# A change to a kernel

A Trainium2 kernel in Tile. Each change is traced through the code before it is run; then its result is given, and at the end why.

## The inputs

From the reference program:

~~~python
D_MODEL = 1024
BATCH = 1
SEQ = 256
DEPTH = 2
F32 = jnp.float32
CTX_LEN = 256
GRID_W = 64
N_EVEN = (DEPTH + 1) // 2
N_ODD = DEPTH // 2
N_MOD = 6
NORM_EPS = 1e-6
ML_HEADS = 4
ML_DH = 128
ML_W = ML_HEADS * ML_DH
ML_CHUNK = 64
AT_HEADS = 8
AT_KV = 2
AT_G = AT_HEADS // AT_KV
AT_DH = 64
AT_W = AT_HEADS * AT_DH
AT_KVW = AT_KV * AT_DH
Q_BLOCK = 128
ROPE_THETA = 10000.0
ROPE_NF = AT_DH // 4
EV_SPLITS = (ML_W, 2 * ML_W, 3 * ML_W, 4 * ML_W, 4 * ML_W + 4 * ML_HEADS,
             4 * ML_W + 4 * ML_HEADS + AT_W, 4 * ML_W + 4 * ML_HEADS + AT_W + AT_KVW)
EV_IN = 4 * ML_W + 4 * ML_HEADS + AT_W + 2 * AT_KVW
EV_MIX = ML_W + AT_W
S5_W = 512
S5_GSIZE = 16
S5_GROUPS = S5_W // S5_GSIZE
S5_N = 64
S5_CHUNK = 128
SSD_HEADS = 8
SSD_P = 64
SSD_W = SSD_HEADS * SSD_P
SSD_G = 2
SSD_N = 128
SSD_CONV = 3
SSD_CHUNK = 128
SSD_CONV_CH = SSD_W + 2 * SSD_G * SSD_N
OD_SPLITS = (S5_W, S5_W + SSD_W, S5_W + SSD_W + SSD_CONV_CH)
OD_MIX = S5_W + SSD_W
MOE_GROUPS = 4
~~~

The reference program's inputs, by name, type and shape:

~~~text
x: float32 [1, 256, 1024]
c: float32 [1, 1024]
ctx: float32 [1, 256, 1024]
c_ctx: float32 [1024]
ada_w: float32 [2, 1024, 6144]
ada_b: float32 [2, 6144]
norm_mix: float32 [2, 1024]
norm_ffn: float32 [2, 1024]
ev_w_in: float32 [1, 1024, 2832]
ev_w_out: float32 [1, 1024, 1024]
ml_gate_b: float32 [1, 16]
ml_norm: float32 [1, 512]
at_q_norm: float32 [1, 64]
at_k_norm: float32 [1, 64]
od_w_in: float32 [1, 1024, 2064]
od_w_out: float32 [1, 1024, 1024]
s5_a_re: float32 [1, 2, 32, 64]
s5_a_im: float32 [1, 2, 32, 64]
s5_log_dt: float32 [1, 2, 32]
s5_b_re: float32 [1, 2, 32, 64, 16]
s5_b_im: float32 [1, 2, 32, 64, 16]
s5_c_re: float32 [1, 2, 32, 16, 64]
s5_c_im: float32 [1, 2, 32, 16, 64]
s5_d: float32 [1, 512]
s5_glu_w: float32 [1, 512, 512]
s5_glu_b: float32 [1, 512]
ssd_conv_w: float32 [1, 3, 1024]
ssd_conv_b: float32 [1, 1024]
ssd_dt_bias: float32 [1, 2, 8]
ssd_a_log: float32 [1, 2, 8]
ssd_d: float32 [1, 8]
ssd_norm: float32 [1, 512]
moe_gr_w: float32 [2, 1024, 4]
moe_gr_b: float32 [2, 4]
moe_er_w: float32 [2, 1024, 16]
moe_er_b: float32 [2, 16]
moe_w_gate: float32 [2, 16, 1024, 512]
moe_w_up: float32 [2, 16, 1024, 512]
moe_w_down: float32 [2, 16, 512, 1024]
~~~

## The kernel

This version passes the check below. Parts that the changes do not touch are left out, as marked.

~~~python
import math
from itertools import chain, cycle
from contextlib import ExitStack, contextmanager
import concourse.bass as bass
import concourse.tile as tile
from concourse import mybir
from concourse._compat import with_exitstack
from concourse.bass import ds
F32 = mybir.dt.float32
F32R = mybir.dt.float32r
BF = mybir.dt.bfloat16
I32 = mybir.dt.int32
# ... lines 13 to 18 left out
D = 1024
KD = 8
T = 512
NT = 4
EPS = 1e-6
NEG = -1.0e30
class Net:
    def __init__(self, ctx, tc, a):
# ... lines 27 to 29 left out
        self.const = ctx.enter_context(tc.tile_pool(name="const", bufs=1))
# ... lines 31 to 46 left out
    def t(self, tag, shape, dt=F32):
        p, sb = next(x for x in reversed(self.pools) if tag in x[1])
        if isinstance(sb[tag], str):
            return self.t(sb[tag], shape, dt)
        if not isinstance(sb[tag], int):
            return self.t(next(sb[tag]), shape, dt)
        return p.tile(list(shape), dt, name=self.nm(tag), tag=tag, bufs=sb[tag])
    def skip(self, tag, n):
        for _ in range(n):
            self.t(tag, [128, 1])
    def ps(self, shape=(128, 512), tag="ps", dt=F32):
        if isinstance(self.npb[tag], str):
            tag = self.npb[tag]
        return self.pp.tile(list(shape), dt, name=self.nm("ps"), tag=tag, bufs=self.npb[tag])
# ... lines 61 to 68 left out
    def rsqrt(self, out, v, scale=1.0):
# ... lines 70 to 83 left out
    def setup(self):
# ... lines 85 to 92 left out
        self.ident = c.tile([128, 128], F32, name="ident")
        nc.vector.tensor_scalar(self.ident, jp, 0.0, None, op0=ALU.is_equal)
# ... lines 95 to 101 left out
    def x(self, i):
        return self.xs[i // 2][:, i % 2, :]
# ... lines 104 to 120 left out
    def ada_a(self, l):
# ... lines 122 to 139 left out
        sc = self.const.tile([128, 2, KD], F32, name=self.nm("sc"), tag="scc", bufs=2)
# ... lines 141 to 175 left out
        for _ in range(n):
# ... lines 177 to 215 left out
                p = self.ps(tag=("ps", "a", "b")[kp % 3])
# ... lines 217 to 232 left out
    def h1T(self, out, xT, sh, sc, chunked=False):
# ... lines 234 to 253 left out
class Even(Net):
# ... lines 255 to 295 left out
    def tra(self, p, hT, w, c0, t0=0):
        for k in range(KD):
            self.mm3(p, [z[:, k, c0:c0 + 128] for z in w], self.hk(hT, k, slice(t0, T)), k == 0, k == KD - 1)
    def attn_prep(self, ax, i, qT, kT, va):
        nc = self.nc
        ss = self.sm.tile([128, 10], F32, name=self.nm("qss"), tag="qss")
        for c0, h0, h1 in ((16, 0, 8), (528, 8, 10)):
# ... lines 303 to 311 left out
        for j, (c0, nh) in enumerate(((16, 8), (528, 2))):
            src = ax[:, c0:c0 + 64 * nh]
            dst = self.t("s2", [128, 512])[:, :64 * nh]
# ... lines 315 to 415 left out
    def mlstm(self, cols, nM, qT, kT, v1, hh):
# ... lines 417 to 419 left out
        for h in range(ML_H):
            W = []
# ... lines 422 to 443 left out
            for sb in range(4):
# ... lines 445 to 447 left out
                for d in range(2):
                    w, offs, _ = W[d]
# ... lines 450 to 452 left out
            for tb in range(4):
                pn = self.ps([128, 2, 129], "b")
                for d in range(2):
                    w, _, where = W[d]
# ... lines 457 to 514 left out
        for j, dst in enumerate((qT, kT)):
# ... lines 516 to 550 left out
    def out_proj0(self, mix):
# ... lines 552 to 554 left out
        ws = []
# ... lines 556 to 578 left out
                p = self.ps([128, 256], ("ps", "a")[c4 % 2])
# ... lines 580 to 589 left out
    def layer0(self):
        with self.phase("E", dict(ps=2, a=2, b=2, o=1, d=1), wh=2, wl=2), self.sub("Eh", hT=4), \
# ... lines 592 to 600 left out
            xT = [self.t("m8", [128, 4, T]) for _ in range(2)]
# ... lines 602 to 621 left out
NE = 16
BESIDE = (1, 1, 1, 1, 1, 1, 2, 2, 3, 3, 4, 4, 6, 5, 0, 0)
class Moe(Even):
# ... lines 625 to 650 left out
    def moe_prep(self, l, nt, conds, hold):
# ... lines 652 to 664 left out
        for c in conds[::-1]:
# ... lines 666 to 673 left out
            for v in (2, 1):
                self.after(nc.sync.dma_start(t[:, 2 - v, :], self.md[l][c:c + 1, v * D:(v + 1) * D].to_broadcast([128, D])), *hold)
            self.As[c] = t[:, 0, :], t[:, 1, :]
        self.lg = self.const.tile([128, nt, 20], F32, name=self.nm("lg"), tag="lg", bufs=1)
    def moe_norm(self, l, j, i, chunk, ss, last):
# ... lines 679 to 685 left out
        xT = self.t("s2", [128, 2, 128])
        for k in range(2):
            self.after(nc.tensor.transpose(q[:, k, :], x[:, chunk * 256 + k * 128:chunk * 256 + k * 128 + 128], self.ident), self.lastM)
        nc.vector.tensor_copy(xT, q)
        for k in range(2):
            kk = 2 * chunk + k
            nc.tensor.matmul(p, xT[:, k, :], self.rwA[c][:, kk, :], start=(kk == 0), stop=(kk == KD - 1))
        f = slice(chunk * 256, chunk * 256 + 256)
        if last and l:
# ... lines 695 to 699 left out
        nc.vector.tensor_scalar(v[:, 1:2], v[:, 0:1], 1.0 / D, EPS, op0=ALU.mult, op1=ALU.add)
# ... lines 701 to 703 left out
        h = self.t("s4", [128, D]) if l == 0 else self.hN[:, j, :]
        if last and l:
            for f in (slice(0, 512), slice(512, 1024)):
                nc.vector.scalar_tensor_tensor(h[:, f], h[:, f], r, self.As[c][1][:, f], op0=ALU.mult, op1=ALU.add)
        elif last:
            nc.scalar.activation(h, x, AF.Copy, scale=r)
# ... lines 710 to 716 left out
    def route(self, lg, nt):
# ... lines 718 to 733 left out
        w = self.const.tile([128, 2, nt], F32, name=self.nm("wj"), tag="wj", bufs=1)
# ... lines 735 to 761 left out
    def ranks(self, nt, V=True):
# ... lines 763 to 775 left out
    def slots(self, nt, C, rnd, tag=""):
        nc, sm = self.nc, self.sm
        p = self.ps([C, 32], "tr")
        for j in range(2):
            for i in range(nt):
                o = sm.tile([128, C], BF, name=self.nm("oh"), tag="ohs", bufs=3)
                nc.vector.tensor_scalar(o, self.slot[:, :C], self.rank[j][:, i:i + 1], float(-C * rnd), op0=ALU.subtract, op1=ALU.is_equal)
# ... lines 783 to 797 left out
    def expert_w(self, l, e, eng=None):
        nc, a = self.nc, self.a
        eng, self.lastD = iter(eng or [nc.sync] * 6), []
        gu = [[self.t("w", [128, 4, 512]) for _ in range(2)] for _ in range(2)]
        wd = [self.t("w", [128, 2, D]) for _ in range(2)]
        for h in range(2):
            for t, nm in zip(gu, ("moe_w_gate", "moe_w_up")):
                self.lastD.append(next(eng).dma_start(t[h], a[nm][l, ds(e, 1)].rearrange("o (p h k) f -> p (o h) k f", h=2, k=4)[:, h]))
        for h in range(2):
            self.lastD.append(next(eng).dma_start(wd[h], a["moe_w_down"][l, ds(e, 1)].rearrange("o (h p k) f -> (o h) p k f", h=2, k=2)[h]))
        return (lambda k: gu[0][k // 4][:, k % 4, :], lambda k: gu[1][k // 4][:, k % 4, :], lambda h, k: wd[h][:, k, :])
    def gather(self, gi, C):
        nc = self.nc
        xg = self.t("xg", [C, D])
        self.lastG = nc.gpsimd.indirect_dma_start(out=xg, out_offset=None, in_=self.h2d[:, :],
                                                  in_offset=bass.IndirectOffsetOnAxis(ap=gi, axis=0))
        xv = xg.rearrange("q (d b) -> q b d", b=KD)
        xT = self.t("xT", [128, KD, C])
        for q in range(2):
            p = self.ps([128, 4, C], "x")
            for k in range(4):
                nc.tensor.transpose(p[:, k, :], xv[:, 4 * q + k, :], self.ident[:C, :C])
            if q:
                nc.scalar.copy(xT[:, 4:8, :], p)
            else:
                nc.vector.tensor_copy(xT[:, 0:4, :], p)
        return xT
    def expert_up(self, xT, ws, C, tag="s2", ps="gu"):
        nc = self.nc
        wg, wu, _ = ws
        P = self.ps(tag=ps)
        Q = self.ps([128, 256], ps) if C > 64 else None
        for k in range(KD):
            for j in range(4):
                self.up = nc.tensor.matmul(P[32 * j:32 * j + 32, :], xT[:, k, 32 * (j % 2):32 * (j % 2) + 32], (wg, wu)[j // 2](k),
                                           start=(k == 0), stop=(k == KD - 1))
            for j in range(4 if C > 64 else 0):
                nc.tensor.matmul(Q[32 * j:32 * j + 32, :], xT[:, k, 64:96], (wg, wu)[j // 2](k)[:, (j % 2) * 256:(j % 2) * 256 + 256],
                                 start=(k == 0), stop=(k == KD - 1))
        act = []
        for p, n in ((P, 512), (Q, 256))[:1 + (C > 64)]:
# ... lines 839 to 843 left out
    def expert_down(self, act, ws, si, C):
        nc, wd = self.nc, ws[2]
        tr = self.ps([128, 384], "tr")
        n1 = 384 if C > 64 else 256
        for n in range(4):
            h, kk = divmod(n, 2)
            nc.tensor.transpose(tr[:, n * 64:n * 64 + 64], act[0][:, h * 256 + kk:(h + 1) * 256:2], self.ident[0:64, 0:64])
        for kk in range(2 if C > 64 else 0):
            nc.tensor.transpose(tr[:, 256 + kk * 64:320 + kk * 64], act[1][:, kk::2], self.ident[0:64, 0:64])
        aT = self.t("aT", [128, 384])
        nc.vector.tensor_copy(aT[:, :n1], tr[:, :n1])
        O = self.ps(tag="o")
        O2 = self.ps([128, 256], "o") if C > 64 else None
        for n in range(4):
            h, kk = divmod(n, 2)
            for j in range(4):
                hf, b = divmod(j, 2)
                nc.tensor.matmul(O[32 * j:32 * j + 32, :], aT[:, n * 64 + 32 * b:n * 64 + 32 * b + 32], wd(h, kk)[:, hf * 512:hf * 512 + 512],
                                 start=(n == 0), stop=(n == 3))
            o = 256 + kk * 64 + 32 * h
            for c in range(4 if C > 64 else 0):
                nc.tensor.matmul(O2[32 * c:32 * c + 32, :], aT[:, o:o + 32], wd(h, kk)[:, c * 256:c * 256 + 256],
                                 start=(n == 0), stop=(n == 3))
        y = self.t("y2", [128, 512])
        nc.scalar.copy(y, O)
# ... lines 869 to 880 left out
    def overflow(self, l, tiles, C, ci, g=None):
        nc, nt = self.nc, len(tiles)
# ... lines 883 to 885 left out
        with self.tc.If(cnt > C):
            self.to_dram(l, nt)
            gt = self.dr.tile([NE, R, C], I32, name=self.nm("gt"))
            st = self.dr.tile([NE, R, 128, nb], I32, name=self.nm("st"))
# ... lines 890 to 894 left out
            with self.tc.For_i(0, NE) as e:
                ws = self.expert_w(l, e)
# ... lines 897 to 900 left out
                for r in range(R):
                    xT = self.gather(gi[:, r:r + 1], C)
                    self.scats = []
                    self.expert_down(self.expert_up(xT, ws, C, "xg", "gu" if l else "o"), ws, [si[:, r, b:b + 1] for b in range(nb)], C)
            self.combine(tiles, l, g)
        self.yd, self.scats = yd, []
    def to_dram(self, l, nt):
        nc = self.nc
        self.yd = self.dr.tile([2 * nt * 128, D], F32, name=self.nm("yd"))
        z = self.t("xg", [128, D])
        nc.gpsimd.memset(z, 0.0)
        if l:
            self.ranks(nt)
            self.h2d = self.dr.tile([nt * 128, D], F32, name=self.nm("h2d"))
        for j in range(nt):
            if l:
                nc.sync.dma_start(self.h2d[j * 128:(j + 1) * 128, :], self.hN[:, j, :])
            for k in range(2):
                nc.sync.dma_start(self.yd[j * 256 + 128 * k:j * 256 + 128 * k + 128, :], z)
    def last_rows(self, nt, C):
        nc, e = self.nc, NE - 1
        w = self.sm.tile([128, 2, nt], F32, name=self.nm("wl"), tag="wl", bufs=1)
        for j in range(2):
            nc.vector.tensor_mul(w[:, j, :], self.wj[:, j, :], self.OH[j][:, :, e])
        nc.vector.tensor_add(w[:, 0, :], w[:, 0, :], w[:, 1, :])
        S = self.t("s2", [128, 512])
        p, pw = self.ps([C, nt, 128], "tr"), self.ps([C, 1], "x")
        for i in range(nt):
            o = S[:, i * 128:i * 128 + C]
# ... lines 930 to 941 stand in the diff
            h, kk = divmod(n, 2)
            nc.tensor.transpose(tr[:, n * 64:n * 64 + 64], act[0][:, h * 256 + kk:(h + 1) * 256:2], self.ident[0:64, 0:64])
        for kk in range(2):
            nc.tensor.transpose(tr[:, 256 + kk * 64:320 + kk * 64], act[1][:, kk::2], self.ident[0:64, 0:64])
# ... lines 946 to 960 stand in the diff
            nc, nt, C, l, beside = self.nc, NT, 96, 0, self.odd_tables()
            ws = {0: self.expert_w(l, 0)}
            self.wj, ci = self.route(self.lg, nt)
            self.ranks(nt)
            gi, si = self.slots(nt, C, 0)
            self.scats = []
            ws[1] = self.expert_w(l, 1, [nc.sync] * 3 + [nc.gpsimd] * 3)
            pre = self.lastD[3:]
            xT, gs = [], []
            for e in range(2):
                xT.append(self.gather(gi[:, e:e + 1], C))
                gs.append(self.lastG)
            for d in pre:
                self.after(d, gs[1])
            self.gathered = gs[1]
            act = None
            for e in range(NE):
                if e + 2 < NE:
                    with self.tc.high_priority(offset=200):
                        xT.append(self.gather(gi[:, e + 2:e + 3], C))
                if e not in ws:
                    ws[e] = self.expert_w(l, e)
                if e:
                    self.expert_down(act, ws[e - 1], [si[:, b, e - 1:e] for b in range(2)], C)
                act = self.expert_up(xT[e], ws[e], C)
                if e == 14:
                    dst, sc = self.last_rows(nt, C)
                for _ in range(BESIDE[e]):
                    next(beside, None)
            for _ in beside:
                pass
            self.s5_cad()
            self.overflow(l, range(nt), C, ci)
            ys = [self.t("w", [128, 2, D]) for _ in range(6)]
            ys = ys[:2] + ys[4:]
            for j in range(nt):
                self.load_y([ys[j][:, k] for k in range(2)], j)
# ... lines 998 to 1041 stand in the diff
        for k in range(2):
            self.nc.sync.dma_start(y[k], self.yd[j * 256:(j + 1) * 256, :].rearrange("(p j) f -> p j f", j=2)[:, k])
    def combine(self, tiles, l, g=None):
        nc, w = self.nc, self.wj
        for j, i in enumerate(tiles):
            y = [self.t("xg", [128, D]) for _ in range(2)]
            self.load_y(y, j)
            r = 0 if i < 2 else 1
            nc.scalar.activation(y[0], y[0], AF.Copy, scale=w[:, 0, j:j + 1])
            nc.vector.scalar_tensor_tensor(y[0], y[1], w[:, 1, j:j + 1], y[0], op0=ALU.mult, op1=ALU.add)
            if g is None:
                nc.sync.dma_start(y[1], self.gate(l, r))
            nc.gpsimd.tensor_mul(y[0], y[0], g[r] if g else y[1])
            nc.vector.tensor_add(self.x(i), self.x(i), y[0])
    def slot_cols(self, nt, w):
        nc, sm = self.nc, self.sm
        self.ranks(nt, False)
        p = self.ps([128, 2, 16], "o")
# ... lines 1060 to 1067 left out
        sc = sm.tile([128, 2, 16], F32, name=self.nm("scol"), tag="scol", bufs=1)
        nc.vector.tensor_copy(sc, p)
        return sc
    def pick(self, e0, nt):
# ... lines 1072 to 1078 left out
        xT = self.t("xT", [128, KD, 256])
        for kp in range(KD // 2):
# ... lines 1081 to 1086 left out
            o = xT[:, 2 * kp:2 * kp + 2, :]
# ... lines 1088 to 1091 left out
        return [xT[:, :, 64 * i:64 * i + 64] for i in range(4)]
    def expert_tr(self, act):
        nc = self.nc
        tr = self.ps([128, 256], "o")
        for n in range(4):
            h, kk = divmod(n, 2)
            self.after(nc.tensor.transpose(tr[:, n * 64:n * 64 + 64], act[0][:, h * 256 + kk:(h + 1) * 256:2], self.ident[0:64, 0:64]), self.up)
        aT = self.t("aT", [128, 256])
        nc.vector.tensor_copy(aT, tr)
        return aT
    def expert_out(self, aT, ws, e, sc):
        nc, wd = self.nc, ws[2]
        dst = self.t("D", [128, 256], F32R)
        nc.vector.tensor_scalar(dst, self.trow, sc[:, 0, e:e + 1], None, op0=ALU.is_equal)
        O = self.ps(tag="o")
        for n in range(4):
            h, kk = divmod(n, 2)
            for j in range(4):
                hf, b = divmod(j, 2)
                nc.tensor.matmul(O[32 * j:32 * j + 32, :], aT[:, n * 64 + 32 * b:n * 64 + 32 * b + 32], wd(h, kk)[:, hf * 512:hf * 512 + 512],
                                 start=(n == 0), stop=(n == 3))
        y = [self.t(t, [128, 512], F32R) for t in ("yh", "yl")]
        nc.scalar.activation(y[0], O, AF.Copy, scale=sc[:, 1, e:e + 1])
        nc.vector.scalar_tensor_tensor(y[1], O, sc[:, 1, e:e + 1], y[0].bitcast(F32), op0=ALU.mult, op1=ALU.subtract)
        return y, dst
    def expert_sum(self, r, acc, first, last):
        y, dst = r
        for j in range(len(acc)):
            for z in range(2):
                for hf in range(2):
                    h = slice(64 * hf, 64 * hf + 64)
                    self.nc.tensor.matmul(acc[j][hf], dst[h, j * 128:(j + 1) * 128], y[z][h, :], start=(first and z == 0), stop=(last and z == 1))
    def moe1(self, out):
        nc, nt, C = self.nc, 2, 64
        self.yd = None
        with self.phase("M1", dict(gu=2, x=1, o=1, acc=4, tr="o"), wb=2), self.sub("M1h", hs=2), self.sub("M1e", we=2), \
                self.sub("M1d", xT=2, S=2, s2=3, aT=2, yh=2, yl=2, D=2, tr=1, y2="yh", xg="w", cy="w"), self.sub("M1w", wd=2), \
                self.sub("M1a", wa=6), self.sub("M1c", wc=4, w=cycle(["wc"] * 4 + ["wa"] * 6 + ["wb"] * 2 + ["we"] * 2 + ["wd"] * 2)):
            with self.tc.high_priority(offset=2000):
                ws = {0: self.expert_w(1, 0, [nc.gpsimd] * 4 + [nc.sync] * 2)}
# ... lines 1132 to 1135 left out
            self.hs = [self.t("hs", [128, nt, D], F32R) for _ in range(2)]
            for j in range(nt):
                for f in (slice(0, 512), slice(512, 1024)):
                    nc.scalar.copy(self.hs[0][:, j, f], self.hN[:, j, f])
                    nc.gpsimd.tensor_sub(self.hs[1][:, j, f], self.hN[:, j, f], self.hs[0][:, j, f].bitcast(F32))
            self.wj, ci = self.route(self.lg, nt)
            xT = self.pick(0, nt)
            sc = self.slot_cols(nt, self.wj)
            acc = [[self.ps(tag="acc") for _ in range(2)] for _ in range(nt)]
            act, res = None, []
            for e in range(NE + 2):
                if e < NE:
                    if e % 4 == 2 and e + 2 < NE:
                        xT += self.pick(e + 2, nt)
                    if e not in ws:
                        ws[e] = self.expert_w(1, e)
                    if e == NE - 1:
                        g = self.t("w", [128, D])
                        nc.sync.dma_start(g, self.md[1][1:2, 3 * D:4 * D].to_broadcast([128, D]))
                prev = act
                if e < NE - 1:
                    act = self.expert_up(xT[e], ws[e], C)
                if 0 < e <= NE:
                    aT = self.expert_tr(prev)
                if e > 1:
                    self.expert_sum(res.pop(0), acc, e == 2, e == NE + 1)
                if 0 < e <= NE:
                    res.append(self.expert_out(aT, ws[e - 1], e - 1, sc))
                if e == NE - 1:
                    act = self.expert_up(xT[e], ws[e], C)
            self.overflow(1, (2, 3), C, ci, {1: g})
            for j in range(nt):
                for hf in range(2):
                    f = slice(512 * hf, 512 * hf + 512)
                    t = self.t("s2", [128, 512])
                    nc.vector.tensor_mul(t, acc[j][hf], g[:, f])
                    x = self.x(2 + j)[:, f]
                    (nc.gpsimd if hf else nc.vector).tensor_add(x, x, t)
# ... lines 1174 to 1178 left out
class Odd(Moe):
    def sm_t(self, shape, tag, dt=F32, bufs=1):
        return self.sm.tile(list(shape), dt, name=self.nm(tag), tag=tag, bufs=bufs)
    def exp_acc(self, out, x):
# ... lines 1183 to 1187 left out
        nc.vector.tensor_scalar(t[1], t[1], 12582912.0, None, op0=ALU.subtract)
# ... lines 1189 to 1209 left out
    def sincos(self, s, c, th):
        nc, sh = self.nc, list(th.shape)
        k, r, q = (self.sm_t(sh, f"sc{i}") for i in range(3))
        nc.vector.tensor_scalar(k, th, 1.0 / (2 * PI), 12582912.0, op0=ALU.mult, op1=ALU.add)
        nc.vector.tensor_scalar(k, k, 12582912.0, None, op0=ALU.subtract)
# ... lines 1215 to 1251 left out
    def s5_params(self):
        nc, raw, br, ld = self.nc, self.raw, self.br, self.ld
        p = self.ps([128, 2, 32], "tr")
        for j in range(2):
            nc.tensor.transpose(p[:, j, :], raw[:, j, :], self.ident[:32, :32])
# ... lines 1257 to 1309 left out
    def s5_v(self, d):
        V = [self.t("v", [128, 16, 8, 16]) for _ in range(2)]
# ... lines 1312 to 1321 left out
    def s5_min(self, V, tags):
        nc, mi = self.nc, []
        for r in range(2):
            m = self.t(tags[r], [128, 16, 128])
            for q in range(4):
                p = self.ps(tag="gu")
                for j in range(4):
                    nc.tensor.transpose(p[:, j * 128:(j + 1) * 128], V[r][:, 4 * q + j].rearrange("p s c -> p (s c)"), self.ident)
                nc.scalar.copy(m[:, 4 * q:4 * q + 4, :].rearrange("p h n -> p (h n)"), p)
                yield
# ... lines 1332 to 1338 left out
    def s5_c(self, j):
        nc = self.nc
        p = self.ps([128, 4, 128], "tr")
        for q in range(4):
            self.after(nc.tensor.transpose(p[:, q, :], self.cr[:, j, q], self.ident), self.up)
        nc.scalar.mul(self.ct[:, j].rearrange("p d h c -> p (d h c)"), p.rearrange("p q f -> p (q f)"), (1.0, -1.0)[j])
    def s5_ca(self, d, r, tags, eng):
        ca, t = self.t(tags[0], [128, 16, 8, 16]), None
        n = len(eng)
        for k, e in enumerate(eng):
            h = slice(16 * k // n, 16 * (k + 1) // n)
            sh = [128, 16 // n, 8, 16]
            b = [self.pw[:, 1:9, j, d * 16:(d + 1) * 16].rearrange("p e h -> p h e")[:, h, :, None].to_broadcast(sh) for j in range(2)]
            c = [self.ct[:, j, d, h, None, :].to_broadcast(sh) for j in range(2)]
            t = self.t(tags[1], sh)
            e.tensor_mul(ca[:, h], c[r], b[0])
            e.tensor_mul(t, c[1 - r], b[1])
            (e.tensor_sub if r else e.tensor_add)(ca[:, h], ca[:, h], t)
            yield
        self.cas.append((self.cad[2 * d + r], ca.rearrange("p h e c -> p (h e c)")))
    def s5_cad(self):
        for o, i in self.cas:
            self.nc.sync.dma_start(o, i)
        self.cas = []
    def s5_intra(self, tb):
# ... lines 1364 to 1367 left out
        for x in range(4):
            for gp in range(2):
                p = self.ps([128, 240], "ps")
                h = slice(gp * 64, gp * 64 + 64)
# ... lines 1372 to 1389 left out
                yield
# ... lines 1391 to 1394 left out
        yield
    def s5_out(self, d, tag):
        ca = [self.t(tag, [128, 16, 8, 16]) for _ in range(2)]
        for r in range(2):
            self.nc.sync.dma_start(ca[r].rearrange("p h e c -> p (h e c)"), self.cad[2 * d + r])
        return ca
    def s5_skew(self):
        mt = [self.t(tag, [128, 4, 4, 128]) for tag in ("E", "LL")]
        for g in range(2):
            for s in range(8):
                self.nc.sync.dma_start(mt[g][16 * s:16 * s + 16], self.ed[:, 4 * g:4 * g + 4, :, (7 - s) * 16:(7 - s) * 16 + 128])
        return mt
    def od_w(self, c0):
        w = self.t("w", [128, KD, 128])
        self.nc.sync.dma_start(w, self.a["od_w_in"][0].rearrange("(p k) f -> p k f", k=KD)[:, :, c0:c0 + 128])
        hi, lo = (self.t(t, [128, KD, 128], F32R) for t in ("wh", "wl"))
        self.split(hi, lo, w, self.nc.gpsimd)
        return hi, lo
    def tok(self, hT, k, t0=0):
        return [h[k // 4][:, k % 4, :].rearrange("q (s c) -> q c s", s=8)[:, t0 // 8:, :] for h in hT]
    def trc(self, p, hT, w, t0=0):
        for k in range(KD):
# ... lines 1417 to 1423 stand in the diff
        for hf in range(2):
            w = w if hf == 0 else self.u_w(1)
            for sp in range(4):
# ... lines 1427 to 1432 stand in the diff
                    if j:
                        nc.scalar.copy(o, i)
                    else:
                        nc.vector.tensor_copy(o, i)
            for q in range(2):
                p = self.ps([128, 8, 64], "b")
                for j in range(8):
                    nc.tensor.transpose(p[:, j, :], u2[hf][:, 8 * q + j].rearrange("p s c -> p (s c)"), self.ident[:64, :64])
                o = U[:, 16 * hf + 8 * q:16 * hf + 8 * q + 8, :]
                self.lastU = nc.scalar.copy(o, p) if q else nc.vector.tensor_copy(o, p)
        return U
    def s5_x(self, d, mi, U, xs):
        nc = self.nc
        for r in range(2):
            for q in range(2):
                p = self.ps([128, 8, 64], ("a", "b")[q])
                for j in range(8):
                    gh = 8 * q + j
                    for gp in range(2):
                        self.after(nc.tensor.matmul(p[gp * 64:gp * 64 + 64, j, :], mi[r][:, gh, gp * 64:gp * 64 + 64],
                                                    U[:, 16 * gp + gh, :], start=True, stop=True), self.lastU)
# ... lines 1454 to 1461 left out
    def s5_scan(self, xs):
        nc, x = self.nc, xs.rearrange("p d r j h -> p (d r) j h")
        def step(l, a, b, n, tag):
            t = self.t(tag, [128, 2, 4, n, 16])
            for f in range(2) if n > 1 else (slice(0, 2),):
# ... lines 1467 to 1472 left out
        for l in range(5):
            w = 2 << l
            for c in range(0, SEGS, 4 * w):
                n = min(4, SEGS // w)
                step(l, x[:, :, c + w // 2 - 1:c + n * w:w], x[:, :, c + w - 1:c + n * w:w], n, "s2" if n > 1 else "sct")
# ... lines 1478 to 1483 left out
    def s5_y(self, U, xs, tb):
        nc = self.nc
        pg = self.pg = [self.ps(tag="a") for _ in range(2)]
        for n in range(5):
            for x in range(4):
                for gp in range(2):
                    h = slice(gp * 64, gp * 64 + 64)
                    for q in range(4):
                        gh = 4 * x + q
                        if n == 4:
                            lhs, rhs = U[:, 16 * gp + gh, 32:64], tb[2][gp][:, x, q, :]
                        else:
                            d, r = divmod(n, 2)
# ... lines 1497 to 1503 left out
                if x % 2:
                    yield
    def s5_gelu(self):
        nc, pg = self.nc, self.pg
        g2 = self.t("xsT", [128, 2, 1024])
# ... lines 1509 to 1513 left out
        for hf in range(2):
            p = self.ps(tag="b")
            for t in range(4):
                nc.tensor.transpose(p[:, t * 128:(t + 1) * 128], gl[:, 4 * hf + t].rearrange("p g x c -> p (g x c)"), self.ident)
            o = gT[:, :, 4 * hf:4 * hf + 4, :].rearrange("p q t k -> p t q k")
            i = p.rearrange("p (t q k) -> p t q k", t=4, q=4)
            if hf:
# ... lines 1521 to 1538 left out
    def s5_glu(self, gT, w, mix):
        nc, (wp, bc) = self.nc, w
        for r in range(4):
# ... lines 1542 to 1544 left out
            s = self.t("s2", [128, 256])
            nc.scalar.activation(s, p, AF.Sigmoid, bias=bc[:, r:r + 1])
            nc.vector.tensor_mul(mix[:, r, :].rearrange("p (k t) -> p t k", t=8), s.rearrange("p (t k) -> p t k", t=8), gT[:, r])
    def ssd_consts(self):
        nc, a = self.nc, self.a
        cr = self.t("cy", [4, D])
# ... lines 1551 to 1554 left out
        yield
        p = self.ps([128, 8, 4], "tr")
        for b in range(8):
            self.after(nc.tensor.transpose(p[:, b, :], cr[:, b * 128:(b + 1) * 128], self.ident[:4, :4]), self.up)
# ... lines 1559 to 1563 left out
    def ssd_loads(self):
# ... lines 1565 to 1574 left out
        nc.vector.tensor_reduce(idq, self.ident.rearrange("p (q z c) -> p c q z", q=4, z=2)[:, :, :, 0], axis=AX.X, op=ALU.add)
        self.dk = dk, idq
    def conv(self, hT, blk, out, t0=0):
# ... lines 1578 to 1580 left out
        self.trc(p, hT, self.od_w(1024 + 128 * blk), t0)
        t = self.t("s2", [128, 512])[:, :n]
        nc.scalar.activation(t, p, AF.Identity, bias=self.cw[:, blk, 3:4], scale=self.cw[:, blk, 1:2])
# ... lines 1584 to 1587 left out
    def ssd_dt(self, hT, R):
# ... lines 1589 to 1591 left out
        wd = self.t("wh", [128, KD, 128], F32R)
        nc.gpsimd.memset(wd.bitcast(F32), 0.0)
        nc.scalar.copy(wd[:, :, 0:128], wd.bitcast(F32))
        self.split(wd[:, :, 0:16], wd[:, :, 16:32], wr)
        p = self.ps()
        for k in range(KD):
            for z in range(2):
                nc.tensor.matmul(p, wd[:, k, :], self.tok(hT, k)[z], start=(k == 0 and z == 0), stop=(k == KD - 1 and z == 1))
        dr = self.t("s2", [32, 512])
        nc.vector.tensor_copy(dr, p[0:32, :])
        p = self.ps([128, NT, 2, 16], "o")
        for i in range(NT):
            nc.tensor.transpose(p[:, i].rearrange("p j e -> p (j e)"), dr[:, i * 128:(i + 1) * 128], self.ident[:32, :32])
# ... lines 1605 to 1609 left out
        nc.vector.scalar_tensor_tensor(e, mn, 2.0, dt, op0=ALU.mult, op1=ALU.subtract)
# ... lines 1611 to 1633 left out
        for i in range(2):
            nc.tensor.transpose(p[:, i * 128:(i + 1) * 128], acs[:, 2 + i, :], self.ident)
        ar = self.t("s2", [16, 256])
# ... lines 1637 to 1639 left out
        R["ab"] = [self.t(tag, [128, 16, 128]) for tag in ("v", "acsb")]
# ... lines 1641 to 1656 left out
    def ssd_in(self, hT, R):
        nc = self.nc
        xsT = self.t("xsT", [128, 4, T])
        R["xs"] = xs = self.t("v", [128, NT, 512])
        for b in range(4):
            self.conv(hT, b, xsT[:, b, :])
        for i in range(NT):
            p = self.ps(tag=("a", "b")[i % 2])
            for b in range(4):
                nc.tensor.transpose(p[:, b * 128:(b + 1) * 128], xsT[:, b, i * 128:(i + 1) * 128], self.ident)
# ... lines 1667 to 1672 left out
        for g in range(2):
            self.conv(hT, 4 + g, BT[:, g, :])
        nz = self.t("nz", [128, 2, 1024])
        R["B"] = Bn = nz[:, 0, :].rearrange("p (i f) -> p i f", i=NT)
        for i in range(0, NT, 2):
            p = self.ps([128, 2, 2, 128], "a")
            for ii in range(2):
                for g in range(2):
                    nc.tensor.transpose(p[:, ii, g, :], BT[:, g, (i + ii) * 128:(i + ii + 1) * 128], self.ident)
            nc.scalar.copy(Bn[:, i:i + 2, :], p.rearrange("p i g n -> p i (g n)"))
        for g in range(2):
            self.conv(hT, 6 + g, CT[:, g, :], 256)
# ... lines 1685 to 1690 left out
        for b in range(4):
            p = self.ps([128, 256])
            self.trc(p, hT, self.od_w(512 + 128 * b), 256)
            nc.scalar.activation(zT[:, b, :], p, AF.Silu)
        for i in range(2):
            p = self.ps(tag="a")
            for b in range(4):
                nc.tensor.transpose(p[:, b * 128:(b + 1) * 128], zT[:, b, i * 128:(i + 1) * 128], self.ident)
            nc.scalar.copy(z[:, i, :], p)
    def ssd(self, R, mix):
# ... lines 1701 to 1703 left out
        sts = self.t("xsT", [128, 2, 2, 512])
        for d in range(2):
            order = (0, 1, 2) if d == 0 else (1, 0, 3)
            st = sts[:, d]
            for n, i in enumerate(order):
                xw = self.t("s2", [128, 512])
# ... lines 1710 to 1718 left out
                else:
                    q = st[:, 0, :]
                    t = self.t("s2", [128, 512])
# ... lines 1722 to 1725 left out
            yield
        ss = self.sm_t([128, 2], "sss", bufs=1)
        ys = []
        for i in range(2):
# ... lines 1730 to 1739 left out
            y = self.t("s2", [128, 512])
# ... lines 1741 to 1743 left out
            ys.append(y)
            yield
        for i, y in enumerate(ys):
            for d in range(2):
# ... lines 1748 to 1751 left out
                t = self.t("s2", [128, 512])
# ... lines 1753 to 1755 left out
            yield
        for i, y in enumerate(ys):
            nc.vector.tensor_mul(y, y, R["z"][:, i, :])
            scr = self.t("s2", [128, 512])
# ... lines 1760 to 1763 left out
        for i, y in enumerate(ys):
            nc.vector.scalar_tensor_tensor(y, y, r[:, i:i + 1], self.sng, op0=ALU.mult, op1=ALU.mult)
            p = self.ps()
            for k in range(4):
                self.lastS = nc.tensor.transpose(p[:, k * 128:(k + 1) * 128], y[:, k * 128:(k + 1) * 128], self.ident)
            nc.scalar.copy(mix[:, :, i * 128:(i + 1) * 128], p.rearrange("p (k t) -> p k t", k=4))
            yield
# ... lines 1771 to 1780 left out
    def odd_tables(self):
        self.odd_loads()
        yield
        for j in range(2):
            self.s5_c_loads(j)
            yield
        self.s5_params()
        yield
        ssd_consts = self.ssd_consts()
        next(ssd_consts)
        yield
        for j in range(2):
            self.s5_c(j)
            yield
        next(ssd_consts, None)
        yield
        self.sV = []
        for d in range(2):
            self.sV.append(self.s5_v(d))
            yield
        self.mi = []
        for d in range(2):
            yield from self.s5_min(self.sV[d], ("v" if d else "LL", "v"))
# ... lines 1804 to 1806 left out
        for r in range(2):
            yield from self.s5_ca(0, r, (("v", "xsT")[r], "raw"), [self.nc.vector] * 4)
    def layer1(self):
        nc = self.nc
        with self.phase("O", dict(ps=3, a=2, b=2, o=1), s2=5, s4=2, nz=1, scr=1, acsb=1, m8="nz"), \
                self.sub("O9", xs=1, oc=1, sct=2):
            for tag in ("nz", "acsb"):
                self.skip(tag, 1)
            xT = self.t("xs", [128, KD, T])
            with self.sub("O0"):
                xT = [xT[:, 0:4], xT[:, 4:8]]
                self.xnT(xT, True)
            with self.sub("OA", hT=4, w=2, zT="s4"):
                with self.sub("O1", wh=2, wl=1):
                    hT = self.h1_tiles()
                    w = self.u_w(0)
                    self.h1T(hT, xT, *self.shsc[1], True)
# ... lines 1824 to 1830 stand in the diff
                    self.ssd_dt(hT, R)
                    for d in range(2):
                        self.s5_x(d, self.mi[d], U, xs[:, d])
                    self.s5_scan(xs)
                    self.ssd_in(hT, R)
                    tb = [self.s5_out(0, "v")]
            with self.sub("OC", ca=2, wp=1, E=1, sk="s2"):
                tb.append(self.s5_out(1, "ca"))
                gw = self.glu_w()
                mix = self.t("acsb", [128, KD, 256])
                mix5, mixS = mix[:, 0:4], mix[:, 4:8]
                steps = dict(S=self.ssd(R, mixS), I=self.s5_intra(tb), Y=self.s5_y(U, xs, tb))
                for step in STEPS:
                    next(steps[step], None)
                wo = self.out_w1()
                self.s5_glu(self.s5_gelu(), gw, mix5)
                self.out_proj1((mix5, mixS), wo)
    def out_w1(self):
        nc, wo = self.nc, self.a["od_w_out"][0]
        ws = []
        for c in range(4):
            w, f = self.t("v", [128, KD, 256]), slice(256 * c, 256 * c + 256)
# ... lines 1853 to 1855 left out
            ws.append(w)
        return ws
    def out_proj1(self, mix, ws):
        def mm(p, i, c4):
            for k in range(KD):
                o = self.nc.tensor.matmul(p, mix[k // 4][:, k % 4, i * 128 - 256:i * 128 - 128], ws[c4][:, k, :], start=(k == 0), stop=(k == KD - 1))
# ... lines 1862 to 1864 left out
def trunk_kernel(ctx: ExitStack, tc: tile.TileContext, a, out):
# ... lines 1866 to 1869 left out
    with net.sub("bg", bc=1, pw=1, lam=1, cw=1, aneg=1), net.sub("bv", v=4, LL=1, xsT=1):
# ... lines 1871 to 1879 left out
def kernel(**inputs):
# ... lines 1881 to 1889 left out
    out = nc.dram_tensor("out_0_dram", (1, 256, D), F32, kind="ExternalOutput").ap()
# ... lines 1891 to 1894 left out
~~~

## The check

Each version is built for the chip and then run in the instruction-level simulator with its race detector on. The run must end, and the outputs must be finite and agree with the reference within bounds. A version can fail by a data race, a semaphore race, a deadlock, NaN or inf, wrong values, a read of memory that it has not written, or a refusal by the build. The simulator fills memory that was never written with NaN and refuses most reads of bytes that still belong to an earlier tile. Tile gives a tile its slot at its first write; tiles of one tag take their slots in the order in which the code first writes them, while other ready work may be reordered; a deadlock over slots is found when the kernel is built.

## Change 1, to the kernel above

~~~diff
--- before.py
+++ after.py
@@ -930,12 +930,12 @@
             nc.vector.tensor_scalar(o, self.slot[:, :C], self.R1[:, i, e:e + 1], None, op0=ALU.is_equal)
             nc.tensor.transpose(p[:, i, :], o, self.ident)
             nc.tensor.matmul(pw, o, w[:, 0, i:i + 1], start=(i == 0), stop=(i == nt - 1))
-        dst = self.t("dst", [C, nt * 128], F32R)
+        dst = self.t("dst", [C, nt * 128])
         nc.scalar.copy(dst, p.rearrange("c i t -> c (i t)"))
         sc = self.sm.tile([C, 1], F32, name=self.nm("wls"), tag="wls", bufs=1)
         nc.vector.tensor_copy(sc, pw)
         return dst, sc
-    def last_down(self, act, wd, C, sc):
+    def last_down(self, act, wd, C):
         nc = self.nc
         tr = self.ps([128, 384], "tr")
         for n in range(4):
@@ -946,15 +946,11 @@
         aT = self.t("aT", [128, 4, C])
         nc.vector.tensor_copy(aT[:, :, 0:64], tr[:, 0:256].rearrange("p (n s) -> p n s", n=4))
         nc.vector.tensor_copy(aT[:, :, 64:96].rearrange("p (h k) s -> p h k s", h=2), tr[:, 256:384].rearrange("p (k h s) -> p h k s", k=2, h=2))
-        y = self.t("w", [C, 2, D], F32R)
-        y = [y[:, z, :] for z in range(2)]
         for hf in range(2):
-            O, f = self.ps([C, 512], "o"), slice(512 * hf, 512 * hf + 512)
+            O = self.ps([C, 512], "o")
             for n in range(4):
-                nc.tensor.matmul(O, aT[:, n, :], wd(*divmod(n, 2))[:, f], start=(n == 0), stop=(n == 3))
-            nc.scalar.activation(y[0][:, f], O, AF.Copy, scale=sc)
-            nc.vector.scalar_tensor_tensor(y[1][:, f], O, sc, y[0][:, f].bitcast(F32), op0=ALU.mult, op1=ALU.subtract)
-        return y
+                nc.tensor.matmul(O, aT[:, n, :], wd(*divmod(n, 2))[:, 512 * hf:512 * hf + 512], start=(n == 0), stop=(n == 3))
+            yield O
     def moe0(self):
         with self.phase("M0", dict(x=1, gu=4, tr=1, o=2, ps="gu"), xg=3, xT=2, s2=4, aT=2, y2=2, y1=2, raw=1, dst="raw", cy="xsT"), \
                 self.sub("M0b", wb=5), self.sub("M0a", wa=5, w=chain(["wa"] * 5 + ["v"] * 4, cycle(["wb"] * 5 + ["wa"] * 5))):
@@ -998,44 +994,24 @@
             g = self.t("w", [128, 2, D])
             for r in range(2):
                 nc.sync.dma_start(g[:, r, :], self.gate(l, r))
-            W = [self.t("xg", [128, nt, 128]) for _ in range(2)]
-            for i in range(nt):
-                for j in range(2):
-                    nc.scalar.activation(W[j][:, i], self.ident, AF.Copy, scale=self.wj[:, j, i:i + 1])
-            h0, h1 = slice(0, 512), slice(512, 1024)
-            P = {}
-            def last(i, p, f, start, stop):
-                for z in range(2):
-                    nc.tensor.matmul(p, dst[:, i * 128:(i + 1) * 128], y15[z][:, f], start=(start and z == 0), stop=(stop and z == 1))
-            P[0] = self.ps(tag="gu")
-            for k in range(2):
-                nc.tensor.matmul(P[0], W[k][:, 0, :], ys[0][:, k, h0], start=(k == 0), stop=False)
-            y15 = self.last_down(act, ws[NE - 1][2], C, sc)
+            yg, halves = self.t("w", [C, 2, D]), [slice(512 * hf, 512 * hf + 512) for hf in range(2)]
             for i in range(nt):
                 y, w = ys[i], self.wj[:, :, i:i + 1]
-                nc.scalar.activation(y[:, 0, h1], y[:, 0, h1], AF.Copy, scale=w[:, 0])
-                nc.vector.scalar_tensor_tensor(y[:, 0, h1], y[:, 1, h1], w[:, 1], y[:, 0, h1], op0=ALU.mult, op1=ALU.add)
+                nc.scalar.activation(y[:, 0], y[:, 0], AF.Copy, scale=w[:, 0])
+                for f, e in zip(halves, (nc.vector, nc.gpsimd)):
+                    z, x = y[:, 0, f], self.x(i)[:, f]
+                    nc.vector.scalar_tensor_tensor(z, y[:, 1, f], w[:, 1], z, op0=ALU.mult, op1=ALU.add)
+                    nc.gpsimd.tensor_mul(z, z, g[:, i // 2, f])
+                    e.tensor_add(x, x, z)
+                if i == 1:
+                    for f, O in zip(halves, self.last_down(act, ws[NE - 1][2], C)):
+                        for r in range(2):
+                            nc.vector.scalar_tensor_tensor(yg[:, r, f], O, sc, g[:C, r, f], op0=ALU.mult, op1=ALU.mult)
             for i in range(nt):
-                x, r, q = self.x(i), i // 2, self.ps(tag="gu")
-                if i:
-                    P[i] = self.ps(tag="gu")
-                last(i, P[i], h0, i > 0, i == 0)
-                last(i, q, h1, True, True)
-                if i:
-                    for k in range(2):
-                        nc.tensor.matmul(P[i], W[k][:, i, :], ys[i][:, k, h0], start=False, stop=(k == 1))
-                e = nc.gpsimd if i + 1 < nt else nc.vector
-                t = self.t("s2", [128, 512])
-                nc.vector.tensor_add(t, ys[i][:, 0, h1], q)
-                e.tensor_mul(t, t, g[:, r, h1])
-                e.tensor_add(x[:, h1], x[:, h1], t)
-                t = self.t("s2", [128, 512])
-                nc.vector.tensor_mul(t, P[i], g[:, r, h0])
-                nc.vector.tensor_add(x[:, h0], x[:, h0], t)
-            self.skip("v", 3)
-            for _ in chain(self.s5_ca(1, 0, ("v", "y2"), [nc.vector] * 4), self.s5_ca(1, 1, ("xsT", "xT"), [nc.gpsimd] * 4)):
-                pass
-            self.s5_cad()
+                for f in halves:
+                    p, x = self.ps(tag="gu"), self.x(i)[:, f]
+                    nc.tensor.matmul(p, dst[:, i * 128:(i + 1) * 128], yg[:, i // 2, f], start=True, stop=True)
+                    nc.vector.tensor_add(x, x, p)
     def gate(self, l, r):
         return self.md[l][r:r + 1, 3 * D:4 * D].to_broadcast([128, D])
     def load_y(self, y, j):
@@ -1417,7 +1393,7 @@
             self.mm3(p, [z[:, k, :] for z in w], self.tok(hT, k, t0), k == 0, k == KD - 1)
     def u_w(self, hf):
         return self.in_w(self.a["od_w_in"][0], 256 * hf, 256 * hf + 256, self.nc.gpsimd, ("acsb", "wl")[hf])
-    def s5_u(self, hT, w):
+    def s5_u(self, hT, w, beside):
         nc = self.nc
         u2 = [self.t(tag, [64, 16, 8, 16]) for tag in ("xsT", "nz")]
         U = self.const.tile([128, 32, 64], F32, name="U", tag="x", bufs=2)
@@ -1427,6 +1403,7 @@
                 p = self.ps([128, 256])
                 for k in range(KD):
                     self.mm3(p, self.hk(hT, k, slice(128 * sp, 128 * sp + 128)), [z[:, k, :] for z in w], k == 0, k == KD - 1)
+                next(beside, None)
                 for j in range(2):
                     o = u2[hf][:, :, 2 * sp + j, :]
                     i = p[64 * j:64 * j + 64, :].rearrange("p (g c) -> p g c", c=16)
@@ -1824,7 +1801,12 @@
                     self.odd_consts()
                     self.ssd_loads()
                     xs = self.t("xs", [128, 2, 2, 2 * SEGS, 16])
-                    U = self.s5_u(hT, w)
+                    self.skip("v", 3)
+                    ca = chain(*(self.s5_ca(1, r, (("v", "acsb")[r], "s2"), [(nc.vector, nc.gpsimd)[r]] * 4) for r in range(2)))
+                    U = self.s5_u(hT, w, ca)
+                    for _ in ca:
+                        pass
+                    self.s5_cad()
                     self.skip("v", 3)
                 with self.sub("O2", wh=3, wl=3):
                     R = {}
~~~

### Trace

1. The diff, hunk by hunk.
- `last_rows`: `dst` (tag "dst", alias of "raw") goes from F32R to F32, shape [96, 512].
- `last_down`: drops `sc` and the "w" tile `y`, becomes a generator, and yields each `O` of PSUM tag "o".
- `moe0` tail: diagonal `W` tiles, `P` banks and `last` go. Added are `yg` (tag "w"), in-place combining of `ys`, eight matmuls into "gu", and adds into x. The `s5_ca(1, ...)` work with `skip("v", 3)` leaves.
- `s5_u`: takes `beside` and calls `next` once per `sp`.
- `layer1`: `skip("v", 3)`, then `ca` over tags "v", "acsb" and "s2", a drain, and `s5_cad`.

2. Is `dst` legal as a plain F32 operand? It is written by `nc.scalar.copy(dst, p.rearrange(...))`. The matmul takes `dst[:, i*128:(i+1)*128]`, K=96, M=128, against `yg[:, i // 2, f]`, [96, 512] F32. Both operands are F32 in SBUF from partition 0. Output [128, 512] F32 fills one 2 KiB bank. Legal, and the old hi/lo pair is not needed, since the value is no longer rounded to F32R.

3. Does anything overwrite `dst` before its last read? Its slot is "raw", one buffer, which `s5_ca(0, r, ...)` also uses as scratch. `dst` is written at e=14. `BESIDE` sums through e=13 to 6+4+6+8+6+5 = 35. The printed yields of `odd_tables` are 8 up to the second `ssd_consts`, 2 for V, 16 for `s5_min` and 8 for `s5_ca`, 34 in all, with lines 1804 to 1806 unseen. Even a late scratch tile would come after `dst` in the same code position as before the change. The change removes no protection here.

4. How does the generator run under `zip(halves, self.last_down(...))`? `halves` is asked first. Trip 1: f=0:512, the generator emits six transposes into "tr", two copies into aT, four matmuls into `O`, and yields. Trip 2: f=512:1024, four matmuls into a second "o" slot, yield. On the third request `halves` is exhausted, so the generator is not resumed, and nothing follows its last yield. `hf` agrees with `f` on both trips. Every instruction is emitted.

5. Is `yg` fully written, with the right value? Per `f`, r=0 and 1: `scalar_tensor_tensor(yg[:, r, f], O, sc, g[:C, r, f])`. Four writes cover [96, 2, 1024]. One input is PSUM, `g` is SBUF at partition 0, and `sc` is [96, 1]. VectorE may take one PSUM tensor, so this is legal. The result is O·weight·gate(r). The one-hot transposed to slot × token sends each row to its token; i=0,1 use r=0 and i=2,3 use r=1, which agrees with `r = 0 if i < 2 else 1` in `combine`.

6. Slots of "w". Sixteen experts take 96 draws: 9 from the list, 87 from the cycle. Overflow draws 6 (87 to 92). `ys` draws 93 to 98, residues 3 to 8: wb, wb, wa, wa, wa, wa; the third and fourth are dropped. `g` is residue 9 (wa), `yg` residue 0 (wb). The old `g` and `y` had the same residues. Expert 15's `wd` is at cycle positions 85 and 86, residues 5 and 6 in wa, exactly where the dropped tiles fall. wa has five slots and `wd` holds two of them, so ys[4], ys[5] and `g`, the only three wa tiles written here, do not need the `wd` slots, while the work on i=0,1 now precedes `last_down`. Those first trips need only ys[0], ys[1] and `g`, so no wait circle forms.

7. Combining. i=0: `y[:, 0]` scaled by w0 on ScalarE, then z = y1·w1 + z on VectorE, z·g on GpSimd, x += z on VectorE for half 0 and GpSimd for half 1. i=3 is the same with `g[:, 1, f]`. GpSimd touches SBUF only. Across engines the dependencies are tracked. Could expert 15's unscattered rows inject NaN? The old code multiplied the same `ys` rows by the same weights, through the diagonal for h0 and the same two instructions for h1, and nothing in the diff changes who writes `yd`.

8. Last loop of `moe0`: eight "gu" tiles over four slots, each one matmul with start=True, then `tensor_add(x, x, p)`. p is the only PSUM input. The fifth tile waits for the first add, which depends only on its own matmul and earlier x writes. Starting each bank fresh means no flag is shared between groups.

9. Now the moved `s5_ca`. Before, the order on "v" was skip 3, ca(1,0), then in `layer1` skip 3. Now it is skip 3, ca, skip 3, all in `layer1`. With `mi` holding three "v" slots (d=0 r=1, and d=1 r=0,1) and LL the fourth tile, the one free slot goes to ca. The first `t("v")` happens at the first `next`, after skip 3. The printed code of `s5_u` draws no "v", so the sequence is unchanged.

10. Could "acsb", one buffer, deadlock? `u_w(0)` passes "acsb" to `in_w`, whose body is unseen; that part is read by the hf=0 matmuls. Calls 1 to 4 (hf=0) produce k=0..3 of r=0. Call 5 (hf=1, sp=0) appends r=0 and first draws "acsb", after all hf=0 matmuls have been emitted. Those matmuls do not depend on the new tile. The slot frees, and in the code `u_w(1)`'s split on GpSimd is already ahead of it. Calls 6 to 8 give k=1..3; the drain performs the second append. Then `s5_cad` writes both to DRAM. `R["ab"]` next draws "acsb" after that DMA. It closes.

11. Shapes: ca is [128,16,8,16], 8 KiB, the same as `R["ab"]`'s [128,16,128]. Scratch is [128,4,8,16], 2 KiB, the size of an "s2" tile [128,512], five buffers, each read at once by the following add or subtract. No tile grows.

12. Do ca's sources outlive phase M0? `self.pw` has tag "pw" in the outer "bg" sub. `self.ct` is allocated in lines left out. If its tag were in the M0 phase, this later read would come after that phase's pools are closed. The outer tag "bc" is a possible home, but no printed line shows it.

13. DRAM order: `s5_cad` writes cad[2], cad[3] before `s5_out(1, "ca")` in the code; cad[0], cad[1] were written in `moe0`. `self.cas` was cleared there, so nothing is repeated. "xsT" in `s5_u` now follows ca(0,1), whose DMA came earlier.

14. Weighing. No printed line yields a certain fault. The arithmetic, PSUM operands, slot order and generator counts agree. The riskiest new access is the late read of `self.ct` with the "acsb" write; the latter is closed by `next(beside, None)` reaching r=1 only on the fifth call, while the former rests on an unseen allocation. The forecast is a pass, with the late read of `ct` as the main remaining doubt.

Verdict before the run: it passes the check (chance of passing: 80 in 100).

### Result

The version passed the check.

## Why change 1 passed

A near version produced NaN or inf:

~~~text
NonfiniteError: cad_6485 has 262144 nan elements, 100%
~~~

From that version to this one:

~~~diff
--- before.py
+++ after.py
@@ -1805,4 +1805,6 @@
                     ca = chain(*(self.s5_ca(1, r, (("v", "acsb")[r], "s2"), [(nc.vector, nc.gpsimd)[r]] * 4) for r in range(2)))
                     U = self.s5_u(hT, w, ca)
+                    for _ in ca:
+                        pass
                     self.s5_cad()
                     self.skip("v", 3)
~~~

The weakest place is the second append in `self.cas`. `s5_ca` yields after each of four pieces and reaches `self.cas.append(...)` only when it is resumed once more. `s5_u` calls `next(beside, None)` 2·4 = 8 times. Calls 1 to 4 give the four pieces of r=0. Call 5 appends r=0 and starts r=1, and calls 6 to 8 give its last three pieces. Resumption 9, which appends r=1, comes only from `for _ in ca: pass`. `self.s5_cad()` then has both pairs and writes `self.cad[2]` and `self.cad[3]`, before `s5_out(1, "ca")` reads them.

The near version differs only in lacking that drain. Its `s5_cad` sees one pair, so `self.cad[3]` is never written, although its tile is computed in full. The message fits: 262144 elements, 100% NaN, is 128·16·8·16, the whole of one of the four parts `self.cad[0]` to `self.cad[3]`. That it is `self.cad[3]` is likely, since the message gives only `cad_6485`. The rule comes from the code, a generator's tail running only on a further resumption, and from the check, which fills unwritten memory with NaN.

On a chip. No chip run of this version is shown, and a pass in the simulator leaves that open.

The trace in hindsight. The forecast was right. Step 10 decided it: it counts calls 1 to 8, places the first append in call 5, and says "the drain performs the second append", which the near version's run bears out. Step 14 ranks the late read of `self.ct` and the "acsb" write above that append, so the real weak point is closed but not named as the riskiest. The pass settles, for this check, the doubt of step 12 about the late read of `ct` and that of step 10 about the "acsb" slot. Step 12 rested on left-out lines and a guess, step 10 on the unseen body of `in_w`, and step 3 in part on unseen lines in `odd_tables`.

To carry over. When generator work is moved beside a loop that calls `next` a fixed number of times, count the resumptions including the one that runs the code after the last yield. Check that a drain stands before the call that uses what that tail records.
